# Low-half subtraction of the key/value weight chunks, and the lead-in order of chunk 1, in the decoder-step kernel

A Trainium2 kernel in raw Bass, reviewed for correctness before it was run.

## The reference

~~~python
import jax, jax.numpy as jnp
from jax import lax
import numpy as np
D_MODEL = 1024
BATCH = 1
SEQ = 512
DEPTH = 1
DEC_BATCH = 8
DEC_SEQ = 1
PAST_LEN = 4096
PAGE_SIZE = 128
D_A = D_MODEL
D_B = D_MODEL
N_MEM = 256
N_XHEADS = 4
D_XHEAD = D_MODEL // N_XHEADS
D_X = N_XHEADS * D_XHEAD
N_BRANCH = 3
K_A = 3
K_B = 31
D_FF = -(-8 * D_MODEL // (3 * 256)) * 256
SPLIT_SIZES = (D_A, D_A, D_A, D_B, D_B, D_X, N_BRANCH * D_MODEL)
D_IN = sum(SPLIT_SIZES)
EPS = 1e-6
kernel_name = "gated_branch_conv_xattn_decoder_step"
def rmsnorm(x, g):
    x32 = x.astype(jnp.float32)
    y = x32 * lax.rsqrt(jnp.mean(x32 * x32, axis=-1, keepdims=True) + EPS)
    return y.astype(x.dtype) * g
def layernorm(x, g, b):
    x32 = x.astype(jnp.float32)
    mu = jnp.mean(x32, axis=-1, keepdims=True)
    var = jnp.mean(jnp.square(x32 - mu), axis=-1, keepdims=True)
    y = (x32 - mu) * lax.rsqrt(var + EPS)
    return y.astype(x.dtype) * g + b
def causal_dwconv(buf, u, w):
    seq = jnp.concatenate([buf.astype(u.dtype), u], axis=1)
    taps = w.shape[0]
    out = lax.conv_general_dilated(
        seq, w.astype(seq.dtype)[:, None, :], window_strides=(1,), padding="VALID",
        dimension_numbers=("NWC", "WIO", "NWC"), feature_group_count=u.shape[-1])
    return out, seq[:, seq.shape[1] - (taps - 1):, :]
def mem_kv(mem, norm_mem, w_k, w_v):
    m = rmsnorm(mem, norm_mem)
    k = jnp.einsum("bmd,dhe->bmhe", m, w_k)
    v = jnp.einsum("bmd,dhe->bmhe", m, w_v)
    return k, v
def layer(x, buf_a, buf_b, mem_k, mem_v, norm_mix, w_in, b_gate, conv_a_w, w_out_a,
          conv_b_w, conv_b_bias, ln_b_g, ln_b_b, w_out_b, w_out_x, w_o,
          norm_ffn, w_ff_gate, w_ff_up, w_ff_down):
    bsz, t, _ = x.shape
    xn = rmsnorm(x, norm_mix)
    proj = xn @ w_in
    cuts = [int(c) for c in np.cumsum(SPLIT_SIZES)[:-1]]
    a_b, a_c, a_x, b_val, b_glu, q, gate_logits = jnp.split(proj, cuts, axis=-1)
    ya, new_a = causal_dwconv(buf_a, a_c * a_x, conv_a_w)
    ya = (a_b * ya) @ w_out_a
    ub = b_val * jax.nn.sigmoid(b_glu)
    yb, new_b = causal_dwconv(buf_b, ub, conv_b_w)
    yb = jax.nn.silu(layernorm(yb + conv_b_bias, ln_b_g, ln_b_b)) @ w_out_b
    qh = q.reshape(bsz, t, N_XHEADS, D_XHEAD)
    s = jnp.einsum("bthe,bmhe->bhtm", qh, mem_k.astype(qh.dtype)).astype(jnp.float32)
    p = jax.nn.softmax(s * (D_XHEAD ** -0.5), axis=-1).astype(x.dtype)
    o = jnp.einsum("bhtm,bmhe->bthe", p, mem_v.astype(x.dtype)).reshape(bsz, t, D_X)
    yx = o @ w_out_x
    g = jax.nn.sigmoid(gate_logits + b_gate).reshape(bsz, t, N_BRANCH, D_MODEL)
    merged = g[:, :, 0] * ya + g[:, :, 1] * yb + g[:, :, 2] * yx
    h = x + merged @ w_o
    hn = rmsnorm(h, norm_ffn)
    h = h + (jax.nn.silu(hn @ w_ff_gate) * (hn @ w_ff_up)) @ w_ff_down
    return h, new_a, new_b
def setup_inputs(seed: int = 0) -> dict:
    key = jax.random.key(seed)
    ks = jax.random.split(key, 32)
    f32 = jnp.float32
    def nrm(k, shape, scale):
        return jax.random.normal(k, shape, f32) * scale
    def gain(k, shape):
        return 1.0 + 0.05 * jax.random.normal(k, shape, f32)
    L = DEPTH
    return {
        "x_prompt": nrm(ks[0], (BATCH, SEQ, D_MODEL), 1.0),
        "x_sample": nrm(ks[1], (DEC_BATCH, DEC_SEQ, D_MODEL), 1.0),
        "mem_prompt": nrm(ks[2], (BATCH, N_MEM, D_MODEL), 1.0),
        "cache_mem_k": nrm(ks[3], (L, DEC_BATCH, N_MEM, N_XHEADS, D_XHEAD), 1.0),
        "cache_mem_v": nrm(ks[4], (L, DEC_BATCH, N_MEM, N_XHEADS, D_XHEAD), 1.0),
        "state_conv_a": nrm(ks[5], (L, DEC_BATCH, K_A - 1, D_A), 1.0),
        "state_conv_b": nrm(ks[6], (L, DEC_BATCH, K_B - 1, D_B), 1.0),
        "norm_mix": gain(ks[7], (L, D_MODEL)),
        "w_in": nrm(ks[8], (L, D_MODEL, D_IN), D_MODEL ** -0.5),
        "b_gate": nrm(ks[9], (L, N_BRANCH * D_MODEL), 0.1),
        "conv_a_w": nrm(ks[10], (L, K_A, D_A), K_A ** -0.5),
        "w_out_a": nrm(ks[11], (L, D_A, D_MODEL), D_A ** -0.5),
        "conv_b_w": nrm(ks[12], (L, K_B, D_B), K_B ** -0.5),
        "conv_b_bias": nrm(ks[13], (L, D_B), 0.1),
        "ln_b_g": gain(ks[14], (L, D_B)),
        "ln_b_b": nrm(ks[15], (L, D_B), 0.1),
        "w_out_b": nrm(ks[16], (L, D_B, D_MODEL), D_B ** -0.5),
        "norm_mem": gain(ks[17], (L, D_MODEL)),
        "w_k": nrm(ks[18], (L, D_MODEL, N_XHEADS, D_XHEAD), D_MODEL ** -0.5),
        "w_v": nrm(ks[19], (L, D_MODEL, N_XHEADS, D_XHEAD), D_MODEL ** -0.5),
        "w_out_x": nrm(ks[20], (L, D_X, D_MODEL), D_X ** -0.5),
        "w_o": nrm(ks[21], (L, D_MODEL, D_MODEL), D_MODEL ** -0.5),
        "norm_ffn": gain(ks[22], (L, D_MODEL)),
        "w_ff_gate": nrm(ks[23], (L, D_MODEL, D_FF), D_MODEL ** -0.5),
        "w_ff_up": nrm(ks[24], (L, D_MODEL, D_FF), D_MODEL ** -0.5),
        "w_ff_down": nrm(ks[25], (L, D_FF, D_MODEL), D_FF ** -0.5),
        "norm_final": gain(ks[26], (D_MODEL,)),
    }
def reference(x_prompt, x_sample, mem_prompt, cache_mem_k, cache_mem_v, state_conv_a,
              state_conv_b, norm_mix, w_in, b_gate, conv_a_w, w_out_a, conv_b_w,
              conv_b_bias, ln_b_g, ln_b_b, w_out_b, norm_mem, w_k, w_v, w_out_x, w_o,
              norm_ffn, w_ff_gate, w_ff_up, w_ff_down, norm_final):
    hp, hs = x_prompt, x_sample
    bp = x_prompt.shape[0]
    mk_p, mv_p, ca_p, cb_p, ca_s, cb_s = [], [], [], [], [], []
    for l in range(DEPTH):
        lp = (norm_mix[l], w_in[l], b_gate[l], conv_a_w[l], w_out_a[l], conv_b_w[l],
              conv_b_bias[l], ln_b_g[l], ln_b_b[l], w_out_b[l], w_out_x[l], w_o[l],
              norm_ffn[l], w_ff_gate[l], w_ff_up[l], w_ff_down[l])
        k_p, v_p = mem_kv(mem_prompt, norm_mem[l], w_k[l], w_v[l])
        zero_a = jnp.zeros((bp, K_A - 1, D_A), hp.dtype)
        zero_b = jnp.zeros((bp, K_B - 1, D_B), hp.dtype)
        hp, na_p, nb_p = layer(hp, zero_a, zero_b, k_p, v_p, *lp)
        hs, na_s, nb_s = layer(hs, state_conv_a[l], state_conv_b[l],
                               cache_mem_k[l], cache_mem_v[l], *lp)
        mk_p.append(k_p); mv_p.append(v_p)
        ca_p.append(na_p); cb_p.append(nb_p)
        ca_s.append(na_s); cb_s.append(nb_s)
    y_prompt = rmsnorm(hp, norm_final)
    y_sample = rmsnorm(hs, norm_final)
    return (y_prompt, y_sample, jnp.stack(mk_p), jnp.stack(mv_p), jnp.stack(ca_p),
            jnp.stack(cb_p), jnp.stack(ca_s), jnp.stack(cb_s))
_drawn_inputs = setup_inputs
def setup_inputs(seed=0):
    import zlib
    import numpy as np
    out = dict(_drawn_inputs(seed))
    spreads = {}
    factors = {'ln_b_g': 3.178}
    for name, (base, spread) in spreads.items():
        noise = np.random.default_rng([zlib.crc32(name.encode()), seed]).standard_normal(out[name].shape)
        drawn = base * np.exp(spread * noise) if base else spread * noise
        out[name] = __import__('jax').numpy.asarray(drawn.astype(out[name].dtype))
    for name, factor in factors.items():
        out[name] = (out[name] * factor).astype(out[name].dtype)
    return out
~~~

## The kernel before

This version passed the check below.

Parts that the change does not touch are left out, as marked.

~~~python
import itertools
from contextlib import ExitStack
import numpy as np
import concourse.bass as bass
from concourse import mybir
P = 128
D = 1024
KT = D // P
TP, TS = 512, 8
TOK = TP + TS
HALF = TOK // 2
N_MEM, NH, DH = 256, 4, 256
K_A, K_B = 3, 31
N_BRANCH = 3
D_FF = 2816
FT = D_FF // P
CW = 256
HK = KT // 2
EPS = 1e-6
BATCHES = ((0, 2), (2, 4), (4, 7))
PAD = K_B - 1
SLOT = PAD + TOK
SG = 2 + TOK
MA = 16
WARM = 34
COL_AB, COL_AC, COL_AX, COL_BV, COL_BG, COL_Q, COL_GATE = (n * D for n in range(7))
BR_A, BR_B, BR_X = range(3)
(R_CB, R_MIX, R_BG, R_CA, R_CBIAS, R_LNG, R_LNB, R_FFN, R_MEM, R_ALL) = (
    0, 31, 32, 35, 38, 39, 40, 41, 42, 43)
C_KV, C_B, C_Q, C_CX, C_X, C_BA, C_A, C_GB, C_OB, C_WO, C_F = (
    0, 8, 16, 20, 28, 36, 40, 48, 52, 56, 60)
PARTS = ((0, 4), (4, 6), (10, 4), (14, 8))
PAIRS = HK
SEVEN = 8
GLU_SEVEN = range(3, 8)
SEVENS = (*(C_B + j for j in GLU_SEVEN), *range(C_A + 2, C_A + 8, 2), C_GB, C_GB + 1)
# ... lines 37 to 40 left out
def nth(c):
    return SEVENS.index(c)
def halves_in(c):
    return 16 * sum(n % 2 == c % 2 for n in SEVENS[:nth(c) + 1])
# ... lines 45 to 52 left out
ORDER = ffn_order()
S_END = len(ORDER)
S_LAST = S_END - 4
STRETCHES = ((0, HALF), (HALF, TOK))
GROUPS = ((0, 1), (2, 3, 4))
SCALE_DVE = (((0, 0, D),), ((2, 0, D // 2), (2, D // 2, D), (4, 0, D)))
SCALE_ACT = (((1, 0, D),), ((3, 0, D // 2), (3, D // 2, D)))
ROWS_AT = {(0, 4): (((2, 0, 0), (0, 1)),), (0, 6): (((2, 1, 0), (0, 1)),),
           (1, 4): (((2, 0, 1), (2, 3)), ((2, 1, 1), (4,))), (1, 6): (((3, 1, 0), (2, 3)), ((2, 1, 0), (4,)))}
SUMS_AT = ((3, 0, 0), (3, 0, 0))
COLUMN = (0, 1, 2, 4, 3)
AHEAD = (2, 3)
# ... lines 65 to 81 left out
    if s < SEVEN:
        return 16 * ((C_F + s) // 2 + 1)
    return landed(s - 2) + (48 if is_seven(s) else 16)
def rests(s):
    return 16 * sum(is_seven(n) and not is_lead(n) for n in range(s % 2, s + 1, 2))
def negatives(s):
    return sum(is_seven(n) and not is_lead(n) for n in range(s))
def leads(s):
    return sum(is_lead(n) for n in range(s))
def his(s):
    return sum(3 if is_seven(n) else 2 for n in range(SEVEN, s))
def los(s):
    return 2 * (s - SEVEN)
def pair_slot(pair):
    return next(pair - k0 // 2 for k0, kn in PARTS if k0 <= 2 * pair < k0 + kn)
SUB = (*range(C_B + 2), C_CX + 2, C_CX + 4)
OWN = C_OB + 1
def number_uses():
    T, n = {}, 0
    def use(name, count=1):
        nonlocal n
        T[name] = n
        n += count
    for c in range(8):
        use(f"kv{c}")
        if c == 0:
            use("rm")
        if c == 3:
            use("rr")
    use("b", 16)
    for h in range(NH):
# ... lines 113 to 121 left out
    use("pt3")
    use("c1")
    use("o3")
    for q in range(1, 8):
        use(f"cx{q}", 2)
        if q == 1:
            use("sm")
# ... lines 129 to 144 left out
def decoder_step(nc, x_prompt, x_sample, x_t, mem_prompt, mem_t, cache_mem_k, cache_mem_v, state_conv_a,
# ... lines 146 to 148 left out
    ALU, ACT, AX = mybir.AluOpType, mybir.ActivationFunctionType, mybir.AxisListType
    T = number_uses()
# ... lines 151 to 162 left out
    CH_B = KT * CW * 4
    o_raw, o_wh, o_wl = 0, 2 * CH_B, 4 * CH_B
    o_bh = 6 * CH_B
    ACTV = KT * TOK
    BIG = 3 * ACTV
# ... lines 168 to 187 left out
    SET_B = 7 * PAIRS * P * 4
# ... lines 189 to 198 left out
    X_B = PAIRS * 7 * HALF * 4
# ... lines 200 to 232 left out
    xn_f = at("xn_f", [P, KT, TOK], f32, o_mg)
    sw = [[at(f"sw_{n}{i}", [P, 4, PAIRS, P], f32r, o + 4 * HK * 4 * P * m) for m, n in enumerate("hl")]
          for i, o in enumerate((o_h, o_mg, o_bl + 4 * ACTV))]
    sw_f = [at(f"sw_f{i}", [P, 4, PAIRS * P], f32, o + 4 * HK * 4 * P) for i, o in enumerate((o_h, o_mg, o_bl + 4 * ACTV))]
    def quarters(w):
        return w[:, :, :, :].rearrange("p s k n -> p s (k n)").rearrange("p s (b n) -> p s b n", b=4)
# ... lines 239 to 292 left out
    with ctx:
        acc = [ctx.enter_context(nc.psum_tensor(f"acc{n}", [P, 2, 512], f32)) for n in range(4)]
        def sem(name):
            return ctx.enter_context(nc.semaphore(name))
# ... lines 297 to 301 left out
        w_neg = sem("w_neg")
        w_sub = sem("w_sub")
        w_rest = [sem("w_rest0"), sem("w_rest1")]
        w_own = sem("w_own")
# ... lines 306 to 311 left out
        sb_in = sem("sb_in")
        kv_sub = sem("kv_sub")
        rm_copied = sem("rm_copied")
        kv_lo = sem("kv_lo")
# ... lines 316 to 323 left out
        table_loaded = sem("table_loaded")
        refined = sem("refined")
        sumsq = sem("sumsq")
        meansq = sem("meansq")
# ... lines 328 to 425 left out
        y_act = sem("y_act")
        y_out = sem("y_out")
        g_in = sem("g_in")
        stored = sem("stored")
        block = ctx.enter_context(nc.Block())
        def halves(use):
            return acc[use % 4][:, :, 0:HALF]
        def down_slot(p, j):
            return (T["d0"] + 2 * (p % 2) + j) % 4
        def turn(c):
            if isinstance(c, int):
                return sum(n not in SUB for n in range(c % 2, c + 1, 2))
            i, per_pass, offset = c
            return i * (per_pass // 2) + turn(offset)
        def subtracted(c):
            return c if c < C_B else 2 * SUB.index(c) + 2 - C_B - 1
        def kv_subtracted(c):
            return c + 2
        def own(c):
            if isinstance(c, int):
                return 2 * (c - OWN + 1)
            i, per_pass, offset = c
            return i * (2 * per_pass) + 2 * (offset - OWN + 1)
        def last_bank(place):
            p, j, bank = place
            return acc[down_slot(p, j)][:, bank, :]
        def scaled_rows(piece):
            t, a, e = piece
            return y_st[:, t, a:e] if t < 4 else ys_st[:, a:e]
        def row_scale(t):
            return rfin[0:P if t < 4 else TS, COLUMN[t]:COLUMN[t] + 1]
        def rows_in_memory(piece):
            t, a, e = piece
# ... lines 459 to 471 left out
        def gate_places(j):
            return [sgB[:, 2 * j + n // 2, n % 2 * HALF:(n % 2 + 1) * HALF] for n in range(4)]
        squares_at = [sg[:, 0, 0:TOK], sg[:, 1, 0:TOK], *(sgB[:, n, :] for n in range(4, 8)), sg[:, 0, 0:TOK], sg[:, 1, 0:TOK]]
        z_tmp = [ubyb[:, KT, 0:TOK], sg[:, 0, 0:TOK]]
        def two(ap):
            return ap.rearrange("p (h t) -> p h t", h=2)
        def f(ap):
            return ap.bitcast(f32)
        @block.sync
        def _(sp):
            def load(c):
                slot = c % 2
                if c - 2 >= OWN:
                    sp.wait_ge(w_own, own(c - 2))
                elif c - 2 in SUB:
                    if c > 2:
                        sp.wait_ge(w_sub, subtracted(c - 2))
                    if c - 2 < C_B:
                        sp.wait_ge(kv_sub, kv_subtracted(c - 2))
                elif c >= 2:
                    sp.wait_ge(w_rest[slot], turn(c - 2) * 16)
                    if c - 2 in SEVENS:
                        sp.wait_ge(w_hi, 2 * (c - 2) + 2)
                        sp.wait_ge(b_sum, 3 * nth(c - 2) + 3)
                if c in SEVENS:
                    for b, landed_ in ((0, w_half), (2, w_loaded)):
                        sp.dma_start(raw_f[:, slot, b:b + 2, :].rearrange("p b n -> p (b n)"),
                                     w_tiles[c, :, b * PAIRS * P:(b + 2) * PAIRS * P]).then_inc(landed_[slot], 16)
                    return
                sp.dma_start(w_raw[:, slot, :, :].rearrange("p k n -> p (k n)"), w_tiles[c, :, :]).then_inc(w_loaded[slot], 16)
            def rows(n, src):
                count = src.shape[0]
                sp.dma_start(stage[n][0:count, :], src).then_inc(row_in[n], 16)
            def x_rows(n):
                rows(2 + n, x_prompt[0, n * P:(n + 1) * P, :])
            def first_half(h, landed_):
                ks = slice(h * HK, (h + 1) * HK)
                sp.dma_start(mem_x[:, ks, :], mem_t[:, ks, :]).then_inc(mem_in[h], 16)
                sp.dma_start(w_raw[:, 0, ks, :].rearrange("p k n -> p (k n)"),
                             w_tiles[0, :, h * HK * CW:(h + 1) * HK * CW]).then_inc(landed_, 16)
            def x_columns(h):
                ks = slice(h * HK, (h + 1) * HK)
                sp.dma_start(xn_f[:, ks, :], x_t[:, ks, :]).then_inc(x_in[h], 16)
            first_half(0, w_first)
            first_half(1, w_loaded[0])
            rows(0, mem_prompt[0, 0:P, :])
            rows(1, mem_prompt[0, P:2 * P, :])
            load(1)
            x_rows(0)
            x_rows(1)
            load(2)
            x_rows(2)
            x_rows(3)
            rows(6, xs_dram)
            load(3)
            x_columns(0)
            load(4)
            x_columns(1)
            load(5)
            sp.dma_start(sb_x[:, :, :], state_b_t[:, :, :]).then_inc(sb_in, 16)
            sp.dma_start(sa_x[:, :, :], state_a_t[:, :, :]).then_inc(sa_in, 16)
            for c in range(6, C_OB):
                load(c)
            for j in range(4):
                load(C_OB + j)
                if j >= 2:
                    if j == 2:
                        sp.wait_ge(acc_done, T["gb"] + 10)
                    ks = slice((j - 2) * HK, (j - 1) * HK)
                    sp.dma_start(xT[:, ks, :], x_t[:, ks, :]).then_inc(x_again[j - 2], 16)
            for j in range(4):
                load(C_WO + j)
            sp.dma_start(keep_b_out[:, :, :], state_conv_b[0, :, 1:PAD, :]).then_inc(stored, 16)
            sp.dma_start(keep_a_out[:, :, :], state_conv_a[0, :, 1:2, :]).then_inc(stored, 16)
# ... lines 546 to 550 left out
            def raw_free(s):
                if is_seven(s):
# ... lines 553 to 557 left out
                    sp.wait_ge(st_sum, 3 * sevens(s) + 3)
                elif s >= SEVEN:
                    sp.wait_ge(st_lo, los(s) + 2)
                else:
# ... lines 562 to 566 left out
            for s in range(S_END):
                slot = s % 2
                if s < SEVEN or is_down(s):
                    raw_free(s - 2)
                if is_down(s):
# ... lines 572 to 598 left out
        def _(pool):
            nc.gpsimd.memset(ident[:, :], 0.0).then_inc(ident_made, 1)
            nc.gpsimd.memset(ones[:, 0:4], 1.0 / D).then_inc(const_made, 1)
            nc.gpsimd.memset(ones[:, 4:8], EPS).then_inc(const_made, 1)
            nc.gpsimd.memset(st[:, :], 1.0).then_inc(stats_clear, 1)
            pool.wait_ge(ident_made, 1)
            nc.gpsimd.affine_select(out=ident[:, :], in_=ident[:, :], compare_op=ALU.not_equal, fill=1.0,
                                    base=0, pattern=[[-1, P]], channel_multiplier=1).then_inc(ident_made, 1)
            nc.gpsimd.memset(sel[:, :], 1.0).then_inc(sel_made, 1)
            pool.wait_ge(sel_made, 1)
            nc.gpsimd.affine_select(out=sel[:, :], in_=sel[:, :], compare_op=ALU.is_ge, fill=0.0, base=0,
                                    pattern=[[-MA, TS]], channel_multiplier=1).then_inc(sel_made, 1)
            pool.wait_ge(sel_made, 2)
            nc.gpsimd.affine_select(out=sel[:, :], in_=sel[:, :], compare_op=ALU.is_ge, fill=0.0, base=MA - 1,
                                    pattern=[[MA, TS]], channel_multiplier=-1).then_inc(sel_made, 1)
            for c in range(1, OWN):
                if c in SUB:
                    if c == 1:
                        pool.wait_ge(refined, 5)
                    if 2 <= c < C_B + 2:
                        pool.wait_ge(acc_done, T[f"kv{c - 2}"] + 1)
                    elif c >= C_B + 2:
                        pool.wait_ge(acc_done, T["c1" if c == C_CX + 2 else f"cx{c - C_CX - 2}"] + (1 if c == C_CX + 2 else 2))
                    for s in range(1 if c < C_B else 2):
                        ks = slice(s * HK, (s + 1) * HK)
                        pool.wait_ge(w_hi, 2 * c + s + 1)
                        nc.gpsimd.tensor_tensor(w_l[:, c % 2, ks, :], w_raw[:, c % 2, ks, :], f(w_h[:, c % 2, ks, :]),
                                                ALU.subtract).then_inc(w_sub, 1)
                else:
                    pool.wait_ge(w_neg, sum(n not in SUB for n in range(c + 1)))
                    if c in SEVENS:
                        pool.dma_start(wq_l[:, c % 2, 1:4, :].rearrange("p b n -> p (b n)"),
                                       raw_f[:, c % 2, 1:4, :].rearrange("p b n -> p (b n)"),
                                       accum_op=ALU.add).then_inc(w_rest[c % 2], 16)
                        continue
                    pool.dma_start(w_l[:, c % 2, :, :].rearrange("p k n -> p (k n)"),
                                   w_raw[:, c % 2, :, :].rearrange("p k n -> p (k n)"),
                                   accum_op=ALU.add).then_inc(w_rest[c % 2], 16)
            for s in range(SEVEN, S_END):
                if is_seven(s) and not is_lead(s):
                    pool.wait_ge(st_neg, negatives(s) + 1)
                    pool.dma_start(ws_l[s % 2][:, 0:3, :, :].rearrange("p b r n -> p (b r n)"),
                                   raw_f[:, s % 2, 1:4, :].rearrange("p b n -> p (b n)"),
                                   accum_op=ALU.add).then_inc(st_rest[s % 2], 16)
        @block.scalar
        def _(act):
            def done(use):
                act.wait_ge(acc_done, use + 1)
            def hi_part(slot):
                for s in range(2):
                    ks = slice(s * HK, (s + 1) * HK)
                    nc.scalar.activation(w_h[:, slot, ks, :], w_raw[:, slot, ks, :], ACT.Copy).then_inc(w_hi, 1)
            def negative(slot):
                nc.scalar.activation(w_l[:, slot, :, :], w_raw[:, slot, :, :], ACT.Copy, scale=-1.0).then_inc(w_neg, 1)
            def split(c, slot, last_use=None):
                act.wait_ge(w_loaded[slot], (c // 2 + 1) * 16)
                if c >= 2:
                    act.wait_ge(hi_used, c - 1)
                hi_part(slot)
                if c not in SUB and c < OWN:
                    done(last_use)
                    negative(slot)
# ... lines 661 to 673 left out
                                     accum_out=ss[0:rows, n:n + 1]).then_inc(sumsq, 1)
            def memory_hi(h):
                act.wait_ge(mem_in[h], 16)
                for k in range(h * HK, (h + 1) * HK):
                    ins = nc.scalar.activation(mn[0][:, k, :], mem_x[:, k, :], ACT.Copy, scale=param(k, R_MEM))
                ins.then_inc(mem_hi, 1)
            def first_chunk_hi(h, landed_):
                act.wait_ge(landed_, 16)
                ks = slice(h * HK, (h + 1) * HK)
                nc.scalar.activation(w_h[:, 0, ks, :], w_raw[:, 0, ks, :], ACT.Copy).then_inc(w_hi, 1)
            act.wait_ge(prm_in, 16)
            memory_hi(0)
            first_chunk_hi(0, w_first)
            memory_hi(1)
            first_chunk_hi(1, w_loaded[0])
            squares(0, P)
            squares(1, P)
            def root(batch):
                a, b = BATCHES[batch]
                act.wait_ge(meansq, batch + 1)
                nc.scalar.activation(rs_[:, a:b], ss[:, a:b], ACT.Sqrt).then_inc(rootsq, 1)
            def kv_out(c):
                act.wait_ge(acc_read, T[f"kv{c}"] + 1)
                if c < 4:
                    act.dma_start(mem_kt_out[:, 2 * c:2 * c + 2, :], kv_f[:, c % 2, :, :]).then_inc(kv_stored[c % 2], 16)
                    dst = kT[0][:, 2 * c:2 * c + 2, :]
                else:
                    cols = slice((c - 4) * CW, (c - 3) * CW)
                    act.dma_start(vout[:, :, cols], kv_f[:, c % 2, :, :]).then_inc(kv_stored[c % 2], 16)
                    dst = vM[0][:, :, cols]
                nc.scalar.activation(dst, kv_f[:, c % 2, :, :], ACT.Copy).then_inc(kv_hi, 1)
            def x_high(h):
                act.wait_ge(x_norm, (h + 1) * HK)
                ks = slice(h * HK, (h + 1) * HK)
                nc.scalar.activation(xn[0][:, ks, :], xn_f[:, ks, :], ACT.Copy).then_inc(x_hi, 1)
            root(0)
            split(1, 1)
            squares(2, P)
            squares(3, P)
            for c in range(8):
                if c:
                    split(c + 1, (c + 1) % 2)
                    if c in (1, 2):
                        root(c)
                    kv_out(c - 1)
                if c == 1:
                    for n in (4, 5, 6):
                        squares(n, TS if n == 6 else P)
                if c in (5, 6):
                    x_high(c - 5)
            kv_out(7)
            def load_k(h, u):
                act.dma_start(k_st[:, u * TS:(u + 1) * TS, :], kcache[:, u * TS:(u + 1) * TS, h * DH:(h + 1) * DH]) \
                    .then_inc(k_loaded[u], 16)
            def turned_hi(n):
                act.wait_ge(t_step, n + 1)
                nc.scalar.activation(tx[0][:, n, :, :].rearrange("p r t -> p (r t)"), tx_f[:, n, :], ACT.Copy).then_inc(t_hi, 1)
# ... lines 731 to 749 left out
            def first_copy(c, u, quarter):
# ... lines 751 to 753 left out
                nc.scalar.activation(quarter, acc[u % 4][:, 0, 0:HALF], ACT.Copy).then_inc(b_copy, 1)
            split(C_B + 1, 1, T["b"] - 1)
            for j in range(1, 8):
                n, e = j + 1, j - 1
# ... lines 758 to 763 left out
                if n == 8:
                    split(C_Q, 0, T["b"] + 13)
                elif n not in GLU_SEVEN:
                    split(C_B + n, n % 2, T["b"] + 2 * n - 3)
                else:
                    seven_minus(C_B + n, T["b"] + 2 * n - 3)
                if j in GLU_SEVEN:
                    first_copy(C_B + j, T["b"] + 2 * j, quarters(j)[0])
                if n in GLU_SEVEN:
                    blocks_hi(C_B + n)
                if e % 2 == 0 and e in GLU_SEVEN:
                    act.wait_ge(acc_read, T["b"] + 2 * e + 2)
# ... lines 776 to 796 left out
            for h in range(NH):
                split(C_Q + h + 1, (h + 1) % 2, T["b"] + 15 if h == 0 else T[f"q{h - 1}1"])
                if h == 0:
                    for u in range(2):
# ... lines 801 to 834 left out
            def sample_exp():
                act.wait_ge(acc_read, T["sm"] + 1)
                for h in range(NH):
                    nc.scalar.activation(pT[:, h, :], sc[:, h, :], ACT.Exp, bias=nb_s[:, h:h + 1], scale=DH ** -0.5,
                                         accum_out=rsum_s[:, h:h + 1]).then_inc(sm_exp, 1)
            split(C_CX + 1, 1, T["q31"])
            probs_t(3)
            c_copy(0, T["c0"])
            act.wait_ge(k_used, 6)
            load_k(3, 1)
            c_copy(1, T["c1"])
            out_t(3)
            load_v(0)
            split(C_CX + 2, 0, T["c1"])
            act.wait_ge(k_used, 8)
            load_v(1)
            for q in range(2, 8):
                split(C_CX + q + 1, (q + 1) % 2, T[f"cx{q - 1}"] + 1)
                if q == 2:
                    sample_exp()
# ... lines 855 to 857 left out
                if q % 2 == 0:
# ... lines 859 to 861 left out
                    for n in range(2):
                        c_copy(n, T[f"cx{q}"] + n)
            for h in (1, 2, 3):
                sample_out(h)
# ... lines 866 to 1062 left out
            for s in range(5, S_END - 1):
                n, e = s + 1, s - 1
                if is_seven(n):
# ... lines 1066 to 1069 left out
                    seven_hi_sums(n, 1)
                elif n < SEVEN:
                    plain_hi(n)
                else:
# ... lines 1074 to 1090 left out
            for part_n, (a, b) in enumerate(STRETCHES):
# ... lines 1092 to 1096 left out
                nc.scalar.activation(rfin[:, cols], ssy[:, cols], ACT.Sqrt).then_inc(y_root, 1)
                act.wait_ge(refined, 19 + 4 * part_n)
                for piece in SCALE_ACT[part_n]:
                    scaled, r = scaled_rows(piece), row_scale(piece[0])
# ... lines 1101 to 1106 left out
        def _(dve):
            V = nc.vector
# ... lines 1109 to 1113 left out
            def step(ins):
                nonlocal steps
                ins.then_inc(refined, 1)
                steps += 1
                dve.wait_ge(refined, steps)
            def refine(v, root, t, r):
                step(V.reciprocal(r, root))
# ... lines 1121 to 1140 left out
            def memory_lo(h):
                dve.wait_ge(mem_hi, h + 1)
                for k in range(h * HK, (h + 1) * HK):
                    ins = V.scalar_tensor_tensor(mn[1][:, k, :], mem_x[:, k, :], param(k, R_MEM), f(mn[0][:, k, :]),
                                                 ALU.mult, ALU.subtract)
                ins.then_inc(mem_lo, 1)
            def chunk_lo(c, h):
                if c >= 2:
                    done(T[f"kv{c - 2}"])
                dve.wait_ge(w_hi, 2 * c + h + 1)
                ks = slice(h * HK, (h + 1) * HK)
                V.tensor_tensor(w_l[:, c % 2, ks, :], w_raw[:, c % 2, ks, :], f(w_h[:, c % 2, ks, :]), ALU.subtract) \
                    .then_inc(kv_sub, 1)
            def kv_scaled(c):
                use = T[f"kv{c}"]
                done(use)
                if c >= 2:
# ... lines 1158 to 1175 left out
            def x_scaled(h):
                dve.wait_ge(x_in[h], 16)
                for k in range(h * HK, (h + 1) * HK):
                    V.scalar_tensor_tensor(xn_f[:, k, :], xn_f[:, k, :], param(k, R_MIX), r_rep[:, :],
                                           ALU.mult, ALU.mult).then_inc(x_norm, 1)
            def x_low(h):
                dve.wait_ge(x_hi, h + 1)
                ks = slice(h * HK, (h + 1) * HK)
                V.tensor_tensor(xn[1][:, ks, :], xn_f[:, ks, :], f(xn[0][:, ks, :]), ALU.subtract).then_inc(x_lo, 1)
            memory_lo(0)
            chunk_lo(0, 0)
            memory_lo(1)
            chunk_lo(0, 1)
            mean_rows(0)
            refine_rows(0)
            for c in range(8):
                if c < 7:
                    chunk_lo(c + 1, 1)
                if c == 0:
                    mean_rows(1)
                    done(T["rm"])
                    V.tensor_copy(rm_rep[:, :], acc[T["rm"] % 4][:, 0, 0:N_MEM]).then_inc(rm_copied, 1)
                    dve.wait_ge(rm_copied, 1)
                if c in (1, 2):
                    refine_rows(c)
                if c == 4:
                    rr = T["rr"]
                    done(rr)
                    V.tensor_copy(r_rep[:, 0:2 * P], acc[rr % 4][:, 0, 0:2 * P])
                    V.tensor_copy(r_rep[:, 2 * P:TOK], acc[rr % 4][:, 1, 0:TOK - 2 * P]).then_inc(acc_read, 1)
                    dve.wait_ge(acc_read, rr + 1)
                    x_scaled(0)
                kv_scaled(c)
# ... lines 1209 to 1224 left out
            def conv(tile, steps):
                y = ubyb_f[:, bass.ds(tile * SLOT, TP)]
                for k in steps:
                    if not isinstance(tile, int) or tile or k:
                        dve.wait_ge(cv_step, tile * K_B + min(k, K_B))
                    if k == K_B:
# ... lines 1231 to 1244 left out
            CV = K_B + 1
# ... lines 1246 to 1302 left out
            def last_sums(c, u, places):
                k, before = nth(c), combs(c)
                c11, c12, c21, c22 = places
                P_, X, Y, Z = (acc[(u + n // 2) % 4][:, n % 2, 0:HALF] for n in range(4))
# ... lines 1307 to 1316 left out
            def glu_product(j):
                n = j - 1
                dve.wait_ge(b_sig, GLU_SEVEN[0] + nth(C_B + j) // 2 + 1)
                dve.wait_ge(b_comb, combs(C_B + j) + 5)
                V.tensor_tensor(ubyb[:, n + 1:n + 3, PAD:SLOT], ubyb[:, n + 1:n + 3, PAD:SLOT], sg[:, :, 2:SG], ALU.mult) \
                    .then_inc(acc_read, 2)
# ... lines 1323 to 1327 left out
            for j in range(1, 8):
                n, e = j + 1, j - 1
                if e in GLU_SEVEN:
                    last_sums(C_B + e, T["b"] + 2 * e, quarters(e))
                    if e % 2:
                        glu_product(e)
                elif e % 2:
                    plain_product(e, 1)
                if j == 2:
# ... lines 1337 to 1339 left out
                if n in GLU_SEVEN:
                    if n == GLU_SEVEN[0]:
                        for s in range(2):
                            dve.wait_ge(kv_stored[s], 16 * 4)
                    seven_sums(C_B + n, 0, T["b"] + 2 * n - 3)
                if j in GLU_SEVEN:
                    first_sums(C_B + j, T["b"] + 2 * j, quarters(j))
                if n in GLU_SEVEN:
                    seven_sums(C_B + n, 1)
                    sums_low(C_B + n, 0)
                    sums_low(C_B + n, 1)
                if j not in GLU_SEVEN:
                    if j % 2:
                        plain_product(j, 0)
                elif GLU_SEVEN[0] == j and j % 2:
                    dve.wait_ge(b_sig, j + 1)
                    V.memset(mx[:, 0:1], 0.0).then_inc(acc_read, 2)
                taps((0, 0, 0, 3, 2, 2, 2, 6)[j])
            last_sums(C_B + 7, T["b"] + 14, quarters(7))
            glu_product(7)
            taps(2)
# ... lines 1361 to 1716 left out
            for n in range(KT):
# ... lines 1718 to 1721 left out
                if n % HK == 0:
                    dve.wait_ge(x_again[n // HK], 16)
                V.tensor_tensor(two(h_sb[:, n, :]), halves(use), two(xT[:, n, :]), ALU.add).then_inc(acc_read, 1)
                if n:
# ... lines 1726 to 1846 left out
            def combine(s, out):
                u, k = first_use(s), sevens(s)
                m1, u2, v, u3 = (cp[s % 2][:, n, :] for n in range(4))
                P_, X, Y, Z = (acc[(u + n // 2) % 4][:, n % 2, 0:HALF] for n in range(4))
# ... lines 1851 to 1998 left out
        def _(pe):
            M = nc.tensor
            def free(use):
                if not isinstance(use, int) or use >= 4:
                    pe.wait_ge(acc_read, use - 3)
            def flip(out, src):
                rows = src.shape[0]
                return M.transpose(out, src, ident[0:rows, 0:rows])
            def tile_hi(slot, j, use, x, k_at=0, ks=KT, start=True, first_half=None, ready=None, k_first=0):
                out = acc[use % 4]
                cols = slice(j * P, (j + 1) * P)
                for k in range(k_first, ks):
                    if ready is not None:
                        pe.wait_ge(ready[0], ready[1] + k + 1)
                    if first_half is not None and k % HK == 0:
                        pe.wait_ge(w_hi, first_half(k // HK))
                    for xs in x:
                        for b in range(2):
# ... lines 2017 to 2020 left out
            def tile_lo(slot, j, use, x, k_at=0, ks=KT, stop=True, loaded=None, low_by_dma=False):
                out = acc[use % 4]
                cols = slice(j * P, (j + 1) * P)
                if isinstance(loaded, int) and loaded in SUB:
                    pe.wait_ge(w_sub, subtracted(loaded))
                elif isinstance(loaded, int) and loaded < OWN or loaded is not None and low_by_dma:
                    pe.wait_ge(w_rest[slot], turn(loaded) * 16)
                elif loaded is not None:
                    pe.wait_ge(w_own, own(loaded))
                for k in range(ks):
# ... lines 2031 to 2040 left out
            def chunk(c, slot, use, static, x, ready=None, between=None):
# ... lines 2042 to 2045 left out
                if ready is not None:
                    for j in range(2):
                        free(use + j)
                    for s, j in itertools.product(range(2), range(2)):
                        last = tile_hi(slot, j, static + j, x, k_first=s * HK, ks=(s + 1) * HK,
                                       ready=None if j else ready, first_half=None if j else halves_of)
                    if between is not None:
# ... lines 2053 to 2073 left out
            def kv_high(c, h, part_x):
                out, ks = acc[T[f"kv{c}"] % 4], range(h * HK, (h + 1) * HK)
                for j in range(2):
                    cols = slice(j * P, (j + 1) * P)
                    for k in ks:
                        if c < 4:
                            last = M.matmul(out[:, j, 0:N_MEM], w_h[:, c % 2, k, cols], mn[part_x][:, k, :],
                                            start=k == 0 and part_x == 0, stop=False)
                        else:
                            last = M.matmul(out[:, j, 0:CW], mn[part_x][:, k, cols], w_h[:, c % 2, k, :],
                                            start=k == 0 and part_x == 0, stop=False)
                return last
            def kv_end(c):
                out = acc[T[f"kv{c}"] % 4]
                for j in range(2):
                    cols = slice(j * P, (j + 1) * P)
                    for k in range(KT):
                        if j == 0 and k == 0 and c:
                            pe.wait_ge(w_sub, subtracted(c))
                        if j == 0 and (k == HK or c == 0 and k == 0):
                            pe.wait_ge(kv_sub, kv_subtracted(c) if k else 1)
                        if c < 4:
                            last = M.matmul(out[:, j, 0:N_MEM], w_l[:, c % 2, k, cols], mn[0][:, k, :],
                                            start=False, stop=k == KT - 1)
                        else:
                            last = M.matmul(out[:, j, 0:CW], mn[0][:, k, cols], w_l[:, c % 2, k, :],
                                            start=False, stop=k == KT - 1)
                last.then_inc(acc_done, 1)
            for c in range(8):
                if c == 4:
                    free(T["rr"])
                    pe.wait_ge(refined, 5 * 3)
                    row_scales(T["rr"], ((2, 4), (4, 7)))
                free(T[f"kv{c}"])
                for h in range(2):
                    pe.wait_ge(w_hi, 2 * c + h + 1)
# ... lines 2110 to 2114 left out
                if c == 1:
                    pe.wait_ge(refined, 5)
                    row_scales(T["rm"], ((0, 2),))
                kv_end(c)
# ... lines 2119 to 2125 left out
            def seven_products(c, u, tx):
# ... lines 2127 to 2129 left out
                P_, X = (acc[u % 4][:, b, 0:HALF] for b in range(2))
                Y, Z = (acc[(u + 1) % 4][:, b, 0:HALF] for b in range(2))
# ... lines 2132 to 2141 left out
                for n, (out, w, x) in enumerate(((Y, s1, t1), (X, s2, t2), (P_, a11, b11), (Z, a22, t4), (P_, a12, b21),
                                                 (X, s3, t3), (Y, s4, b22))):
                    if n < 2:
                        pe.wait_ge(b_hi, 2 * k + n + 1)
                    elif n == 2:
                        pe.wait_ge(w_hi, 2 * c + 2)
                    elif n > 3:
                        pe.wait_ge(*((b_copy, k + 1) if n == 4 else (b_uv, 2 * k + n - 4)))
                    for r in range(PAIRS):
# ... lines 2151 to 2154 left out
                    if n < 2:
                        pe.wait_ge(b_lo, 2 * k + n + 1)
                    elif n == 2:
                        pe.wait_ge(w_rest[slot], turn(c) * 16)
                    for r in range(PAIRS):
# ... lines 2160 to 2163 left out
            for j in range(8):
                if j not in GLU_SEVEN:
                    chunk(C_B + j, j % 2, T["b"] + 2 * j, T["b"] + 2 * j, xn)
                    continue
                if j == GLU_SEVEN[0]:
                    pe.wait_ge(t_lo, 4)
                seven_products(C_B + j, T["b"] + 2 * j, tx)
            def q_tile(h, j):
                use = T[f"q{h}{j}"]
# ... lines 2173 to 2220 left out
            free(T["c0"])
            tile(0, 0, T["c0"], xn, c=C_CX).then_inc(acc_done, 1)
            probs_t(3)
            free(T["c1"])
            tile(0, 1, T["c1"], xn).then_inc(acc_done, 1)
            out_t(3)
            def sample_out(h):
# ... lines 2228 to 2246 left out
            for q in range(1, 8):
                chunk(C_CX + q, q % 2, T[f"cx{q}"], T[f"cx{q}"], xn, between=max_columns if q == 2 else None)
                if q == 1:
                    max_rows()
# ... lines 2251 to 2292 left out
            def seven(s):
# ... lines 2294 to 2296 left out
                P_, X = (acc[u % 4][:, b, 0:HALF] for b in range(2))
                Y, Z = (acc[(u + 1) % 4][:, b, 0:HALF] for b in range(2))
# ... lines 2299 to 2328 left out
            EVEN = ((0, HALF), (HALF, TOK))
# ... lines 2330 to 2356 left out
            HIGH, LOW = ((0, 0), (0, 1)), ((1, 0),)
# ... lines 2358 to 2442 left out
_OUTS = [(1, TP, D), (TS, 1, D), (P, KT, N_MEM), (1, 1, N_MEM, NH, DH), (P, KT, TS + K_A - 1), (P, KT, TS + PAD),
         (TS, K_A - 2, D), (TS, PAD - 1, D)]
def kernel(**inputs):
# ... lines 2446 to 2487 left out
    for name, a in sent.items():
        a = _np.ascontiguousarray(a)
        arrays[f"in_{name}_dram"] = a
        args.append(nc.dram_tensor(f"in_{name}_dram", a.shape, _mybir.dt.from_np(a.dtype), kind="ExternalInput").ap())
    for i, shape in enumerate(_OUTS):
        args.append(nc.dram_tensor(f"out_{i}_dram", shape, _mybir.dt.float32, kind="ExternalOutput").ap())
# ... lines 2494 to 2505 left out
~~~

## The change

The kernel splits fp32 weights into a high and a low float32r part. This version gives both halves of the low part of all eight key/value chunks to VectorE, so GpSimd no longer shares that work. Chunks 8 and 9 move to the path that later chunks already use, in which ScalarE writes the negated high part and an accumulating DMA adds the raw weights. Chunk 1 is also loaded and split earlier, ahead of the memory-row statistics, so that TensorE gets its second chunk sooner.

~~~diff
--- before.py
+++ after.py
@@ -93,9 +93,9 @@
 def los(s):
     return 2 * (s - SEVEN)
 def pair_slot(pair):
     return next(pair - k0 // 2 for k0, kn in PARTS if k0 <= 2 * pair < k0 + kn)
-SUB = (*range(C_B + 2), C_CX + 2, C_CX + 4)
+SUB = (*range(C_B), C_CX + 2, C_CX + 4)
 OWN = C_OB + 1
 def number_uses():
     T, n = {}, 0
     def use(name, count=1):
@@ -437,11 +437,11 @@
                 return sum(n not in SUB for n in range(c % 2, c + 1, 2))
             i, per_pass, offset = c
             return i * (per_pass // 2) + turn(offset)
         def subtracted(c):
-            return c if c < C_B else 2 * SUB.index(c) + 2 - C_B - 1
+            return 2 * (SUB.index(c) - C_B) + 2
         def kv_subtracted(c):
-            return c + 2
+            return 2 * c + 2
         def own(c):
             if isinstance(c, int):
                 return 2 * (c - OWN + 1)
             i, per_pass, offset = c
@@ -483,12 +483,12 @@
                 slot = c % 2
                 if c - 2 >= OWN:
                     sp.wait_ge(w_own, own(c - 2))
                 elif c - 2 in SUB:
-                    if c > 2:
-                        sp.wait_ge(w_sub, subtracted(c - 2))
                     if c - 2 < C_B:
                         sp.wait_ge(kv_sub, kv_subtracted(c - 2))
+                    else:
+                        sp.wait_ge(w_sub, subtracted(c - 2))
                 elif c >= 2:
                     sp.wait_ge(w_rest[slot], turn(c - 2) * 16)
                     if c - 2 in SEVENS:
                         sp.wait_ge(w_hi, 2 * (c - 2) + 2)
@@ -513,11 +513,11 @@
                 ks = slice(h * HK, (h + 1) * HK)
                 sp.dma_start(xn_f[:, ks, :], x_t[:, ks, :]).then_inc(x_in[h], 16)
             first_half(0, w_first)
             first_half(1, w_loaded[0])
+            load(1)
             rows(0, mem_prompt[0, 0:P, :])
             rows(1, mem_prompt[0, P:2 * P, :])
-            load(1)
             x_rows(0)
             x_rows(1)
             load(2)
             x_rows(2)
@@ -610,17 +610,12 @@
                                     pattern=[[-MA, TS]], channel_multiplier=1).then_inc(sel_made, 1)
             pool.wait_ge(sel_made, 2)
             nc.gpsimd.affine_select(out=sel[:, :], in_=sel[:, :], compare_op=ALU.is_ge, fill=0.0, base=MA - 1,
                                     pattern=[[MA, TS]], channel_multiplier=-1).then_inc(sel_made, 1)
-            for c in range(1, OWN):
+            for c in range(C_B, OWN):
                 if c in SUB:
-                    if c == 1:
-                        pool.wait_ge(refined, 5)
-                    if 2 <= c < C_B + 2:
-                        pool.wait_ge(acc_done, T[f"kv{c - 2}"] + 1)
-                    elif c >= C_B + 2:
-                        pool.wait_ge(acc_done, T["c1" if c == C_CX + 2 else f"cx{c - C_CX - 2}"] + (1 if c == C_CX + 2 else 2))
-                    for s in range(1 if c < C_B else 2):
+                    pool.wait_ge(acc_done, T["c1" if c == C_CX + 2 else f"cx{c - C_CX - 2}"] + (1 if c == C_CX + 2 else 2))
+                    for s in range(2):
                         ks = slice(s * HK, (s + 1) * HK)
                         pool.wait_ge(w_hi, 2 * c + s + 1)
                         nc.gpsimd.tensor_tensor(w_l[:, c % 2, ks, :], w_raw[:, c % 2, ks, :], f(w_h[:, c % 2, ks, :]),
                                                 ALU.subtract).then_inc(w_sub, 1)
@@ -685,8 +680,9 @@
             memory_hi(0)
             first_chunk_hi(0, w_first)
             memory_hi(1)
             first_chunk_hi(1, w_loaded[0])
+            split(1, 1)
             squares(0, P)
             squares(1, P)
             def root(batch):
                 a, b = BATCHES[batch]
@@ -706,14 +702,13 @@
                 act.wait_ge(x_norm, (h + 1) * HK)
                 ks = slice(h * HK, (h + 1) * HK)
                 nc.scalar.activation(xn[0][:, ks, :], xn_f[:, ks, :], ACT.Copy).then_inc(x_hi, 1)
             root(0)
-            split(1, 1)
             squares(2, P)
             squares(3, P)
             for c in range(8):
                 if c:
-                    split(c + 1, (c + 1) % 2)
+                    split(c + 1, (c + 1) % 2, T["kv6"] if c == 7 else None)
                     if c in (1, 2):
                         root(c)
                     kv_out(c - 1)
                 if c == 1:
@@ -1189,8 +1184,9 @@
             mean_rows(0)
             refine_rows(0)
             for c in range(8):
                 if c < 7:
+                    chunk_lo(c + 1, 0)
                     chunk_lo(c + 1, 1)
                 if c == 0:
                     mean_rows(1)
                     done(T["rm"])
@@ -2087,12 +2083,10 @@
                 out = acc[T[f"kv{c}"] % 4]
                 for j in range(2):
                     cols = slice(j * P, (j + 1) * P)
                     for k in range(KT):
-                        if j == 0 and k == 0 and c:
-                            pe.wait_ge(w_sub, subtracted(c))
-                        if j == 0 and (k == HK or c == 0 and k == 0):
-                            pe.wait_ge(kv_sub, kv_subtracted(c) if k else 1)
+                        if j == 0 and k % HK == 0:
+                            pe.wait_ge(kv_sub, kv_subtracted(c) - (0 if k else 1))
                         if c < 4:
                             last = M.matmul(out[:, j, 0:N_MEM], w_l[:, c % 2, k, cols], mn[0][:, k, :],
                                             start=False, stop=k == KT - 1)
                         else:
~~~

## The check

The check is the build for the chip, then a run in the instruction-level simulator with its race detector on. The run must end, and the outputs must be finite and agree with the reference within bounds. The ways it can end:

A. it passes
B. a data race: two accesses to the same memory (SBUF, PSUM or DRAM) that nothing orders, a PSUM bank conflict among them
C. a semaphore race: a wait that different increments can meet, or an increment or clear that is not ordered with a wait and can change what the wait sees
D. deadlock or hang: instructions wait on each other for ever, whether the build finds the cycle, the simulator stops, or the run times out
E. NaN or inf turns up in an output or on the way
F. wrong values: finite, but they differ from the reference by more than the check allows
G. a read of memory that was never written or still holds another tile's data, or an access out of bounds
H. the build refuses the kernel: no space, an operand or instruction that the hardware rules do not allow, or a check of the builder such as low-precision accumulation
I. the chip stops the program with an error

## The review, before the run

**`kv_sub` (VectorE increments; TensorE and SP wait).** `chunk_lo(0, 0)` and `chunk_lo(0, 1)` bring it to 2. Each trip c < 7 adds two for chunk c+1, so it stands at 2c+2 after chunk c and ends at 16.
- `kv_end(c)` waits for `kv_subtracted(c) - (0 if k else 1)`: 2c+1 at k=0 and 2c+2 at k=4. For c=0 that is 1 and 2; for c=7 it is 15 and 16. These match.
- SP's `load(c)` waits for 2(c-2)+2: load(2) for 2, load(8) for 14, load(9) for 16. This protects `w_raw`. It also protects `w_h`, because `split(c)` needs the later load, which in turn needs the subtraction that read `w_h`.

**`w_sub` (GpSimd increments).** Only chunks 22 and 24 remain, at two increments each. `SUB.index` gives 8 and 9, so `subtracted` gives 2 and 4. SP's load(24) and load(26) and `tile_lo` use the same function. The new `else` branch no longer waits on `w_sub` for the key/value chunks.

**`w_neg` and `w_rest`, chunks 8 and 9.** Both now satisfy `c not in SUB and c < OWN`, so ScalarE runs `negative`.
- GpSimd's waits become 1, 2, 3 for chunks 8, 9, 10, and ScalarE produces the increments in that order.
- `turn(8)` = `turn(9)` = 1 and `turn(10)` = 2, so SP and `tile_lo` wait for 16, 16, 32.
- Two accumulates never compete on one `w_rest` slot. Chunk 10's DMA needs its negation, then its load, and load(10) already waited for `w_rest[0]` at 16. Chunk 11 is ordered the same way on slot 1.

**`w_l` reuse.**
- For chunk 8, `T["kv6"]` is now passed and `done` waits for kv6, the last reader of slot 0. For chunk 9, `T["b"] - 1` equals `T["kv7"]` (kv7 is use 9, b is use 10). GpSimd used the same conditions before.
- VectorE's first half for c >= 2 is covered by `done(T[f"kv{c - 2}"])`.
- For chunk 1, GpSimd used to wait for `refined` 5. VectorE now writes that half after `refine_rows(0)`, whose steps each wait on `refined`, so the order is at least as strong.

**Deadlock.**
- ScalarE at c=7 now blocks in `done(kv6)` before `kv_out(6)`. Ending kv6 needs `w_hi` 14 (`split(6)` at c=5), `kv_sub` 14 (VectorE trip 5) and `acc_read` 5. None of these needs `kv_out(6)` or the negation.
- VectorE trip 5 needs kv4, `x_hi` and `kv_out` results that ScalarE issued earlier.
- Waiting for kv7 in `split(9)` is safe: `split(7)` and `x_high(1)` came earlier in ScalarE's program.
- The early `split(1, 1)` needs only `w_loaded[1]` = 16, and `load(1)` has no wait. `w_hi` still rises in chunk order.
- The added `chunk_lo(c + 1, 0)` waits for a smaller `w_hi` than the second half that already followed it.

**Shapes and numerics.** The accumulate uses the same whole-slot view as chunk 10. -hi plus raw is the same low part. All bytes of both halves are written before `kv_end` reads them. PSUM numbering and evacuation are unchanged.

**Least trusted place.** This is the move of `split(1, 1)` ahead of `squares(0, P)` and `root(0)`. It writes `w_h` slot 1 before the row statistics and, possibly, before `memory_lo(1)` ends. If `stage` or `mem_x` shared those bytes, `meansq` used to order them and no longer does. The offset lines for those two are not shown. However, `o_raw, o_wh, o_wl = 0, 2 * CH_B, 4 * CH_B` with `o_bh = 6 * CH_B` looks like a region kept for the weights. A hidden literal count of `w_neg` or `w_rest` would be the other risk, but every visible use goes through `turn` or a sum over `SUB`.

Chances: A 88%, B 4%, C 1%, D 3%, E 0.5%, F 2%, G 1%, H 0.5%, I 0%.

Forecast: A.

## The result

The version passed the check. It also gave the right result on a Trainium2 chip.

## Which parts matter

Each of these was run through the same check:

- the change without its part at lines 441 to 491 (from `return c if c < C_B else 2 * SUB.index(c) + 2 - C_B - 1`) of the kernel before: read memory that it had not written, or went out of bounds ("RuntimeError: Attempt to read data for sbuf tensor w_l_51 (id: 8) accessed memory that's uninitialized")
- the change without its part at lines 517 to 622 (from `rows(0, mem_prompt[0, 0:P, :])`) of the kernel before: failed with a data race ("RaceCondition: Single-core race (core 0) / WRITE(w_l_51) without proper synchronization with prior op WRITE(w_l_51) which is Pool instruction #14, but this WRITE is only synchronized with Pool instructions through #8. / Prior Instruction I-514 :  PL TensorTensor wait:S[w_hi]>=3 out=[dt.float32r@w_l_51_set+2048:[[4096, 128], [1, 1024]]] in=[dt.float32@w_raw_49_set+2048:[[4096, 128], [1, 1024]], dt.float32@w_h_50_set+2048:[[4096, 128], [1, 1024]]] op=AluOpType.subtract  update:S[w_sub]++1")
- the change without its part at lines 1193 to 2094 (from `chunk_lo(c + 1, 1)`) of the kernel before: was refused by the build ("ValueError: I-4596: sem-ge-imm wait on semaphore #107 (w_sub) compares with -12, which the hardware reads as unsigned 4294967284. A wait value must be between 0 and 2147483647. /   line 2490, in kernel: r = _run(nc, [arrays], core_ids=[0])")

## Why

The main part of the change moves one producer, the first-half subtraction of chunks 1 to 7, from GpSimd to VectorE. Every count that spoke of the old division has to move with it. Three runs with a part left out show that these pieces hold only together.

**`kv_sub` counts.** VectorE now raises it twice per chunk, so `return 2 * c + 2` is the total after chunk c. `pe.wait_ge(kv_sub, kv_subtracted(c) - (0 if k else 1))` asks for 2c+1 before the first half and 2c+2 before the second. One engine makes all the increments in program order, so each value names one half.

With the old functions kept, `c + 2` makes TensorE wait for only 2 at c=1, k=0. Chunk 0 has already met that, so TensorE may read slot 1 of `w_l` before `chunk_lo(1, 0)` writes it. The run stopped on an uninitialised read of `w_l_51`, which fits. In that variant SP's old `load(3)` would also wait for `w_sub` 1, which only chunk 22 could then supply. That hang was not the failure reported.

**One writer per half.** GpSimd's loop now starts with `for c in range(C_B, OWN):`. With the part holding the old loop kept, the race named a Pool subtraction waiting for `w_hi` 3, which is 2·1+0+1: chunk 1, s=0. Its output at element 2048, length 1024, is the first half of slot 1. The second WRITE is not named in the message. VectorE's new `chunk_lo(c + 1, 0)` at c=0 writes exactly those elements, and nothing orders the two. That part also holds the earlier `load(1)`, whose effect alone was not run.

**`w_sub` numbering.** Only chunks 22 and 24 still use it, and `return 2 * (SUB.index(c) - C_B) + 2` gives 2 and 4. For chunk 1 the same formula gives 2·(1-8)+2 = -12. That is the value the build refused when the old `pe.wait_ge(w_sub, subtracted(c))` stayed. The part left out there also held the new `chunk_lo(c + 1, 0)`. Leaving out that line alone was not run.

**Chunks 8 and 9 on the accumulating DMA.** Leaving `C_B` and `C_B + 1` out of `SUB` changes several places at once, among them ScalarE's `if c not in SUB and c < OWN:`, GpSimd's branch and its `w_neg` total, the branches in SP's `load` and in `tile_lo`, and `turn`. GpSimd waits for `w_neg` 1, 2, 3 at chunks 8, 9, 10. `turn` gives 1, 1, 2. `load(10)` waits for `w_rest[0]` 16, so chunk 8's raw data stays until its DMA lands.

Before ScalarE overwrites `w_l`, `done(last_use)` waits for kv6 at chunk 8 and for use `T["b"] - 1` = 9, kv7, at chunk 9. The new argument `T["kv6"] if c == 7 else None` is needed. With `None`, `use + 1` in `done` would fail in Python while the kernel is built (not run). An earlier use number would let the negation overwrite `w_l` while TensorE still reads it (not run).

**Earlier `split(1, 1)`.** It follows chunk 0's two `w_hi` increments and so still produces 3 and 4. `load(1)` meets no wait. The whole version passed with the race detector on, so no conflict with the row statistics appeared.

**Not settled.** No run left out the ScalarE edits or the `SUB` edit alone. The offsets of `stage` and `mem_x`, which decide whether the early write of `w_h` is clear of them, are not printed. What the change does to speed is not shown either.

## On a chip

The version gave the right result on a Trainium2 chip, so for this kernel that question is answered as far as the reported run goes. In general a simulator pass leaves real timing open: the DMA skill page says that another DMA's write landing between an accumulating DMA's read and write is lost, and for chunks 8 and 9 the printed waits on `w_neg`, `w_rest` and `acc_done` order the other printed writers of `w_l` before or after the DMA.

## The review in hindsight

The forecast was right. The deciding step was counting `kv_sub` with real numbers: "2c+1 at k=0 and 2c+2 at k=4", ending at 16, with SP's loads checked against the same function. The run that kept the old functions shows that this is where the kernel breaks if one side lags.

The second useful step was seeing that `w_sub` now serves only chunks 22 and 24, and that SP no longer asks for it on key/value chunks; TensorE's waits in `kv_end` were counted under `kv_sub`. The refused -12 is what such a leftover wait looks like.

The review checked the order of VectorE's chunk 1 write against the old `refined` 5 condition. Its line "Only chunks 22 and 24 remain" under `w_sub` implies that GpSimd no longer subtracts for chunks 1 to 7, but it did not spell out that each half therefore has a single writer. The line `for c in range(C_B, OWN):` closes that point, and the race in the second run shows that it mattered.

The place named as least trusted, the early `split(1, 1)`, was a fair choice given the offsets that are not printed. No run tested that move alone. The use numbers for kv6 and kv7 and the deadlock walk through `done(kv6)` hold when recounted on the printed lines.

## What to carry to other kernels

When work moves from one engine to another, list every wait on the old semaphore and every wait on the new one, and recompute each with the first few trip numbers. A count left at the old rate can be met too early and let a reader into unwritten memory. Check also that the old engine's loop no longer reaches the moved trips, because two writers of one half that nothing orders are a race even when both write the same values. Evaluate index formulas over every trip that can still call them: a formula that is right for the remaining users can give a negative wait for a removed one.
